# A change to a kernel

A Trainium2 kernel in Tile. Each change is traced through the code before it is run; then its result is given, and at the end why.

## The inputs

From the reference program:

~~~python
D_MODEL = 1024
BATCH = 1
SEQ = 1024
DEPTH = 1
HEAD_DIM = 64
N_HEADS = 8
N_KV_HEADS = 2
GQA_GROUP = N_HEADS // N_KV_HEADS
ATTN_WIDTH = N_HEADS * HEAD_DIM
KV_WIDTH = N_KV_HEADS * HEAD_DIM
CONV_WIDTH = D_MODEL - ATTN_WIDTH
MIX_WIDTH = ATTN_WIDTH + CONV_WIDTH
IN_WIDTH = ATTN_WIDTH + 2 * KV_WIDTH + 2 * CONV_WIDTH
WINDOW = 128
BLOCK = 128
CONV_KERNEL = 31
NUM_BUCKETS = 32
MAX_DISTANCE = 128
D_FF = 4 * D_MODEL
EPS = 1e-6
NEG = -1e30
kernel_name = "hymba_conformer_swa_sink_hybrid"
_first_inputs = setup_inputs
_narrow_inputs = setup_inputs
~~~

The reference program's inputs, by name, type and shape:

~~~text
x: float32 [1, 1024, 1024]
rel_bias: float32 [32, 8]
norm_mix_g: float32 [1, 1024]
w_in: float32 [1, 1024, 1792]
q_norm_g: float32 [1, 64]
k_norm_g: float32 [1, 64]
sinks: float32 [1, 8]
conv_w: float32 [1, 31, 512]
conv_b: float32 [1, 512]
conv_ln_g: float32 [1, 512]
conv_ln_b: float32 [1, 512]
attn_out_g: float32 [1, 512]
conv_out_g: float32 [1, 512]
w_out: float32 [1, 1024, 1024]
norm_mlp_g: float32 [1, 1024]
w_mlp_up: float32 [1, 1024, 4096]
w_mlp_down: float32 [1, 4096, 1024]
~~~

## The kernel

This version passes the check below.

~~~python
import math
from contextlib import ExitStack
import numpy as np
import concourse.bacc as bacc
import concourse.bass as bass
import concourse.tile as tile
from concourse import mybir
from concourse.bass_utils import run_bass_kernel_spmd
from concourse.masks import make_identity
F32 = mybir.dt.float32
F32R = mybir.dt.float32r
AF = mybir.ActivationFunctionType
ALU = mybir.AluOpType
AX = mybir.AxisListType
P = 128
T = 1024
D = 1024
KC = D // P
HT = 512
NB = T // P
DFF = 4096
NF = DFF // P
TAPS = 31
PAD = TAPS - 1
CC = 512
NCT = CC // P
EPS = 1e-6
NEG = -1e30
FC = 2
POOL_EVERY = 100
BOOST = 1500
LAG_C = 4
N0 = 1
ORDER = "u1,u2,u3,k,q0,v,q1,q2,q3"
SCHED = "16,u,2,u,2,u,1,u,1,L,u,1,u,1,u,u,u,u,u,u,2,u,1,u,1,u,1,u,1,u,1,u,1,u,1,u"
LANES = "00,20,01,21;10,30,11,31"
LO0 = "pool"
LO1 = "vector"
PV_NMIX, PV_NMLP, PV_CW, PV_CB, PV_LG, PV_LB, PV_AG, PV_CG, PV_QG, PV_KG, PV_SINK, PV_N = (
    0, 8, 16, 140, 144, 148, 152, 156, 160, 161, 162, 170)
class Builder:
    def __init__(self, ctx, tc, io):
        self.tc = tc
        self.nc = tc.nc
        self.io = io
        e = ctx.enter_context
        self.cp = e(tc.tile_pool(name="cp", bufs=1))
        self.wp = e(tc.tile_pool(name="wp", bufs=3))
        self.ap = e(tc.tile_pool(name="ap", bufs=16))
        self.mp = e(tc.tile_pool(name="mp", bufs=1))
        self.sp = e(tc.tile_pool(name="sp", bufs=2))
        self.ps = e(tc.tile_pool(name="ps", bufs=1, space=bass.MemoryType.PSUM))
        self.dp = e(tc.tile_pool(name="dp", bufs=1, space=bass.MemoryType.DRAM))
        self.uid = 0
        self.y = {}
        self.conv_last = {}
    def nm(self, s):
        self.uid += 1
        return f"{s}_{self.uid}"
    def psum(self, tag):
        n = {"mm": 3, "sc": 2, "tr": 2, "o": 1}[tag]
        return self.ps.tile([P, 512], F32, tag=tag, name=self.nm(tag), bufs=n)
    def a4(self, dtype, name, shape=(P, 1024)):
        return self.ap.tile(list(shape), dtype, tag="a", name=self.nm(name), bufs=16)
    def tmp(self, name, shape=(P, 1024), dtype=F32):
        return self.mp.tile(list(shape), dtype, tag="t", name=self.nm(name), bufs=8)
    def half(self, name, tag="sq", bufs=3):
        return self.sp.tile([P, HT], F32, tag=tag, name=self.nm(name), bufs=bufs)
    def small(self, name, cols, bufs=4):
        return self.sp.tile([P, cols], F32, tag=f"{name}_{cols}", name=self.nm(name), bufs=bufs)
    def dma(self, out, in_):
        self.nc.sync.dma_start(out, in_)
    def chain(self, gens):
        for g in gens:
            for _ in g:
                yield True
    def run(self, gen):
        for _ in gen:
            self.flush()
    def flush(self):
        while self.bg_step(1):
            pass
    def bg_step(self, n):
        for _ in range(n):
            if not self.bg:
                return False
            with self.tc.high_priority(BOOST):
                if next(self.bg[0], None) is None:
                    self.bg.pop(0)
        return True
    def load_w(self, src):
        raw = self.wp.tile([P, 1024], F32, tag="raw", name=self.nm("raw"), bufs=3)
        self.dma(raw, src)
        return raw
    def split_w(self, raw, eng, down=False):
        nc = self.nc
        if down:
            hi, lo = self.a4(F32R, "dh"), self.a4(F32R, "dl")
            nc.scalar.copy(hi, raw)
            eng.tensor_tensor(lo, raw, hi.bitcast(F32), ALU.subtract)
            return hi, lo
        hi = self.wp.tile([P, 1024], F32R, tag="hi", name=self.nm("whi"), bufs=2)
        lo = self.wp.tile([P, 1024], F32R, tag="lo", name=self.nm("wlo"), bufs=2)
        nc.scalar.copy(hi, raw)
        eng.tensor_tensor(lo, raw, hi.bitcast(F32), ALU.subtract)
        return hi, lo
    def plan_w(self, seq):
        self.wseq = seq
        self.wraw = []
        self.wsp = []
    def load_to(self, k):
        while len(self.wraw) < min(k + 1, len(self.wseq)):
            self.wraw.append(self.load_w(self.wseq[len(self.wraw)][0]))
    def split_to(self, k):
        while len(self.wsp) < min(k + 1, len(self.wseq)):
            i = len(self.wsp)
            self.load_to(i)
            self.wsp.append(self.split_w(self.wraw[i], *self.wseq[i][1:]))
    def next_w(self, ahead=1):
        k = self.wk
        self.wk += 1
        self.split_to(k)
        self.load_to(k + 3)
        self.split_to(k + ahead)
        return self.wsp[k]
    def mm3k(self, ps, w, x, kc, first, last):
        nc = self.nc
        ws = slice(kc * P, (kc + 1) * P)
        xh, xl = x
        nc.tensor.matmul(ps, w[0][:, ws], xh, start=first, stop=False)
        nc.tensor.matmul(ps, w[0][:, ws], xl, start=False, stop=False)
        nc.tensor.matmul(ps, w[1][:, ws], xh, start=False, stop=last)
    def mm3(self, ps, w, xs):
        for kc, x in enumerate(xs):
            self.mm3k(ps, w, x, kc, kc == 0, kc == len(xs) - 1)
    def rsqrt(self, out, in_, scale, cols):
        nc = self.nc
        t = self.small("rs", cols)
        nc.vector.tensor_scalar(t, in_, scale, EPS, ALU.mult, ALU.add)
        nc.gpsimd.tensor_tensor(out, t, self.mhalf[:, :cols], ALU.pow)
    def hs(self, h):
        return slice(h * HT, (h + 1) * HT)
    def build(self):
        nc, io = self.nc, self.io
        cp = self.cp
        self.pv = cp.tile([P, PV_N], F32, tag="pv", name="pv")
        nc.scalar.dma_start(self.pv, io["pv"])
        wi, wo = io["w_in"], io["w_out"]
        pl, ve = nc.gpsimd, nc.vector
        names = ORDER.split(",")
        win = {"k": [12], "v": [13], **{f"q{j}": [8 + j] for j in range(4)}, **{f"u{j}": [2 * j, 2 * j + 1] for j in range(4)}}
        lo0, lo1 = ({"pool": pl, "vector": ve}[n] for n in (LO0, LO1))
        nch = NF // FC
        mlp_order = [(c, (0,)) for c in range(N0)] + [(c, (0, 1)) for c in range(N0, nch)] + [(c, (1,)) for c in range(N0)]
        def mw(c):
            return [e for f in range(c * FC, c * FC + FC) for e in ((io["w_up"][f], pl), (io["w_down"][f], pl, True))]
        self.plan_w([(wi[0], ve), (wi[1], ve)] + [(wi[i], pl) for n in names for i in win[n]]
                    + [(wo[m], lo0) for m in range(8)] + [w for c, _ in mlp_order[:N0] for w in mw(c)]
                    + [(wo[m], lo1) for m in range(8)] + [w for c, _ in mlp_order[N0:] for w in mw(c)])
        self.wk = 0
        self.load_to(0)
        self.xraw = []
        for kc in range(KC):
            raw = self.tmp("xraw")
            self.dma(raw, io["xT"][kc * P:(kc + 1) * P, :])
            self.xraw.append(raw)
        self.load_to(2)
        self.ones = cp.tile([P, P], F32, tag="ones", name="ones")
        nc.vector.memset(self.ones, 1.0)
        self.mhalf = cp.tile([P, 16], F32, tag="mhalf", name="mhalf")
        nc.vector.memset(self.mhalf, -0.5)
        self.bones = cp.tile([P, 2], F32, tag="bones", name="bones")
        nc.vector.memset(self.bones, 0.0)
        nc.vector.memset(self.bones[0:64, 0:1], 1.0)
        nc.vector.memset(self.bones[64:128, 1:2], 1.0)
        self.ident = cp.tile([P, P], F32, tag="ident", name="ident")
        make_identity(nc, self.ident)
        warm = cp.tile([P, 1], F32, tag="warm", name="warm")
        nc.scalar.activation(warm, self.mhalf[:, 0:1], AF.Sigmoid)
        self.start()
        self.mix = {}
        self.bg = []
        self.rq_done = set()
        self.build_bias()
        self.qkv_begin()
        self.X = {}
        self.x1g = {}
        self.sumsq = {}
        self.exp_after = None
        self.last_exp = None
        make = {"k": lambda: self.qkv(4), "v": lambda: self.qkv(5), **{f"q{j}": (lambda j=j: self.qkv(j)) for j in range(4)},
                **{f"u{j}": (lambda j=j: self.ug(j)) for j in range(4)}}
        dense = [make[n]() for n in names]
        dense.append(self.out(0))
        for c, hh in mlp_order[:N0]:
            dense.append(self.chunk(c, hh, False))
        dense = self.chain(dense)
        units = [(j, 2 * h + i) for h in range(2) for j in range(4) for i in range(2)]
        st = {}
        n = len(units)
        i = 0
        for tok in SCHED.split(","):
            if tok == "L":
                self.bg.append(self.ln(0))
            elif tok != "u":
                for _ in range(int(tok)):
                    next(dense, None)
                    self.flush()
                continue
            else:
                with self.tc.high_priority(BOOST):
                    if 0 <= i - 1 < n:
                        self.attn_b(st[i - 1])
                    if 0 <= i - LAG_C < n:
                        self.attn_c(st[i - LAG_C])
                    if i < n:
                        st[i] = self.attn_a(*units[i])
                if i - LAG_C == n // 2 - 1:
                    self.bg.append(self.norm_attn(0))
                i += 1
            self.flush()
        assert i == n + LAG_C
        self.run(dense)
        self.bg.append(self.norm_attn(1))
        self.bg.append(self.ln(1))
        self.flush()
        for _ in self.out(1):
            pass
        k = N0
        for c, hh in mlp_order[N0:]:
            last = [h for h in hh if c == (nch - 1 if h == 0 or N0 == 0 else N0 - 1)]
            for _ in self.chunk(c, hh, True, last):
                pass
    def start(self):
        nc = self.nc
        self.hg = [None] * NCT
        self.split_to(0)
        w0 = self.wsp[0]
        self.xg = []
        pss = [self.psum("mm") for _ in range(2)]
        acc = [None, None]
        for kc in range(KC):
            raw = self.xraw[kc]
            hi, lo = self.a4(F32R, "xh"), self.a4(F32R, "xl")
            g = self.pv[:, PV_NMIX + kc:PV_NMIX + kc + 1]
            nc.scalar.activation(hi, raw, AF.Copy, scale=g)
            nc.vector.scalar_tensor_tensor(lo, raw, g, hi.bitcast(F32), ALU.mult, ALU.subtract)
            self.xg.append((hi, lo))
            for h in range(2):
                self.mm3k(pss[h], w0, (hi[:, self.hs(h)], lo[:, self.hs(h)]), kc, kc == 0, kc == KC - 1)
        self.split_to(1)
        w1 = self.wsp[1]
        self.load_to(3)
        rbc = self.cp.tile([P, 1024], F32, tag="rbc", name="rbc")
        for kc in range(KC):
            raw = self.xraw[kc]
            if kc == 0:
                nc.gpsimd.tensor_tensor(rbc, raw, raw, ALU.mult)
            elif kc < 3:
                nc.gpsimd.tensor_tensor(raw, raw, raw, ALU.mult)
                nc.gpsimd.tensor_tensor(rbc, rbc, raw, ALU.add)
            else:
                nc.scalar.square(raw, raw)
                if kc > 3:
                    nc.vector.tensor_tensor(self.xraw[3], self.xraw[3], raw, ALU.add)
        u, gs = self.hg_tile(0), []
        for h in range(2):
            nc.scalar.copy(u[:, self.hs(h)], pss[h])
        self.r = self.cp.tile([P, NB], F32, tag="r", name="r")
        self.rbc = rbc
        with self.tc.high_priority(BOOST):
            nc.vector.tensor_tensor(rbc, rbc, self.xraw[3], ALU.add)
            ps = self.psum("o")
            for b in range(NB):
                bs = slice(b * P, (b + 1) * P)
                nc.tensor.matmul(ps[:, b:b + 1], rbc[:, bs], self.ones[:, 0:1], start=True, stop=True)
            self.rsqrt(self.r, ps[:, :NB], 1.0 / D, NB)
            for h in range(2):
                nc.scalar.copy(rbc[:, self.hs(h)], self.bcast_ps(self.r[:, 4 * h:4 * h + 4]))
        for h in range(2):
            ps = self.psum("mm")
            self.mm3(ps, w1, self.xsl(h))
            g = self.half("g", "xr", 2)
            gs.append(g)
            nc.scalar.copy(g, ps)
        self.wk = 2
        self.split_to(2)
        with self.tc.high_priority(BOOST):
            self.hglu(0, u, gs, nc.vector)
    def xsl(self, h):
        return [(a[:, self.hs(h)], b[:, self.hs(h)]) for a, b in self.xg]
    def bcast_ps(self, col):
        ps = self.psum("tr")
        for i in range(4):
            self.nc.tensor.matmul(ps[:, i * P:(i + 1) * P], col[:, i:i + 1].broadcast_to([P, P]), self.ident,
                                  start=True, stop=True)
        return ps
    def hg_tile(self, ct):
        hg = self.mp.tile([P, PAD + T], F32, tag="hg", name=self.nm("hg"), bufs=4)
        self.nc.gpsimd.memset(hg[:, 0:PAD], 0.0)
        self.hg[ct] = hg
        return hg[:, PAD:PAD + T]
    def hglu(self, ct, u, gs, eng):
        nc = self.nc
        for h in range(2):
            cs = self.hs(h)
            g = gs[h]
            eng.tensor_tensor(g, g, self.rbc[:, cs], ALU.mult)
            nc.scalar.activation(g, g, AF.Sigmoid)
            eng.tensor_tensor(u[:, cs], u[:, cs], self.rbc[:, cs], ALU.mult)
            eng.tensor_tensor(u[:, cs], u[:, cs], g, ALU.mult)
        self.ready = getattr(self, "ready", set()) | {f"{ct}0", f"{ct}1"}
        for lane in LANES.split(";"):
            for name in lane.split(","):
                if name not in self.ready:
                    break
                if name not in self.conv_last:
                    self.conv(int(name[0]), int(name[1]))
    def ug(self, ct):
        nc = self.nc
        u, gs = self.hg_tile(ct), []
        for i in range(2):
            w = self.next_w()
            for h in range(2):
                ps = self.psum("mm")
                self.mm3(ps, w, self.xsl(h))
                if i == 0:
                    t = u[:, self.hs(h)]
                else:
                    t = self.half("g", "xr", 2)
                    gs.append(t)
                nc.scalar.copy(t, ps)
                if i == 1 and h == 1:
                    self.hglu(ct, u, gs, nc.gpsimd)
                yield True
    def conv(self, ct, h):
        nc = self.nc
        name = f"{ct}{h}"
        lane = next(ln.split(",") for ln in LANES.split(";") if name in ln)
        i = lane.index(name)
        p0 = self.tc.cur_priority
        self.tc.cur_priority = 100000 + i * 1000
        y = self.mp.tile([P, HT], F32, tag="y", name=self.nm("y"), bufs=8)
        self.y[ct, h] = y
        for k in range(TAPS):
            src = self.hg[ct][:, h * HT + k:h * HT + k + HT]
            w = self.pv[:, PV_CW + ct * TAPS + k:PV_CW + ct * TAPS + k + 1]
            if k == 0:
                with ExitStack() as es:
                    if i:
                        es.enter_context(self.tc.issue_after(self.conv_last[lane[i - 1]]))
                    nc.vector.tensor_scalar(y, src, w, self.pv[:, PV_CB + ct:PV_CB + ct + 1], ALU.mult, ALU.add)
            else:
                op = nc.vector.scalar_tensor_tensor(y, src, w, y, ALU.mult, ALU.add)
        self.conv_last[name] = op.ins
        self.tc.cur_priority = p0
    def qkv_begin(self):
        nc = self.nc
        self.Q = [self.mp.tile([P, 4, HT], F32, tag="Q", name=self.nm("Q"), bufs=2) for _ in range(2)]
        self.kh = self.mp.tile([P, 1024], F32, tag="f", name="kh", bufs=4)
        self.vraw = self.tmp("vraw")
        self.rq = self.cp.tile([P, 4, NB, 2], F32, tag="rq", name="rq")
        self.rk = self.cp.tile([P, NB, 2], F32, tag="rk", name="rk")
        self.r2 = self.cp.tile([P, NB, 2], F32, tag="r2", name="r2")
        rb = self.r.unsqueeze(2).broadcast_to([P, NB, 2])
        nc.vector.tensor_tensor(self.r2, rb, rb, ALU.mult)
    def qkv(self, j):
        nc = self.nc
        w = self.next_w()
        sqs = []
        for h in range(2):
            cs = self.hs(h)
            ps = self.psum("mm")
            self.mm3(ps, w, self.xsl(h))
            dst = self.Q[h][:, j] if j < 4 else (self.kh[:, cs] if j == 4 else self.vraw[:, cs])
            nc.scalar.copy(dst, ps)
            if j != 5:
                sq = self.half("sq")
                nc.scalar.square(sq, ps)
                sqs.append(sq)
            if h == 1:
                self.bg.append(self.v_tok() if j == 5 else self.qk_stats(j, sqs))
            yield True
    def qk_stats(self, j, sqs):
        nc = self.nc
        st = self.psum("tr")
        for b in range(NB):
            i = b % 4
            nc.tensor.matmul(st[:, 2 * b:2 * b + 2], sqs[b // 4][:, i * P:(i + 1) * P], self.bones, start=True, stop=True)
        stv = st[:, :2 * NB].rearrange("p (b g) -> p b g", g=2)
        t = self.small("qst", 2 * NB, 2)
        tv = t.rearrange("p (b g) -> p b g", g=2)
        nc.vector.tensor_tensor(tv, stv, self.r2, ALU.mult)
        nc.vector.tensor_scalar(t, t, 1.0 / 64, EPS, ALU.mult, ALU.add)
        nc.gpsimd.tensor_tensor(t, t, self.mhalf, ALU.pow)
        yield True
        rb = self.r.unsqueeze(2).broadcast_to([P, NB, 2])
        if j < 4:
            nc.vector.scalar_tensor_tensor(self.rq[:, j], tv, 1.0 / math.sqrt(64.0), rb, ALU.mult, ALU.mult)
            self.rq_done.add(j)
            return
        nc.vector.tensor_tensor(self.rk, tv, rb, ALU.mult)
        for h in range(2):
            ps = self.psum("tr")
            cols = self.half("kc")
            nc.vector.tensor_copy(cols.rearrange("p (b g d) -> p b g d", b=4, g=2),
                                  self.rk[:, 4 * h:4 * h + 4, :].unsqueeze(3).broadcast_to([P, 4, 2, 64]))
            for i in range(4):
                nc.tensor.matmul(ps[:, i * P:(i + 1) * P], cols[:, i * P:(i + 1) * P], self.ident, start=True, stop=True)
            yield True
            cs = self.hs(h)
            nc.vector.scalar_tensor_tensor(self.kh[:, cs], self.kh[:, cs], self.qkg, ps, ALU.mult, ALU.mult)
    def v_tok(self):
        nc = self.nc
        self.v = self.mp.tile([P, NB, P], F32, tag="f", name="v", bufs=4)
        for h in range(2):
            ps = self.psum("tr")
            for i in range(4):
                b = 4 * h + i
                nc.tensor.transpose(ps[:, i * P:(i + 1) * P], self.vraw[:, b * P:(b + 1) * P], self.ident)
            for i in range(4):
                b = 4 * h + i
                nc.scalar.activation(self.v[:, b, :], ps[:, i * P:(i + 1) * P], AF.Copy, scale=self.r[:, b:b + 1])
            yield True
    def build_bias(self):
        nc, io = self.nc, self.io
        self.qkg = self.cp.tile([P, 1], F32, tag="qkg", name="qkg")
        self.nsink = self.cp.tile([P, 4, 2, 2], F32, tag="nsink", name="nsink")
        sk = self.pv[:, PV_SINK:PV_SINK + 8].rearrange("p (g j) -> p j g", g=2)
        for b2 in range(2):
            nc.vector.tensor_scalar(self.nsink[:, :, b2, :], sk, -1.0, None, ALU.mult)
        nc.vector.tensor_tensor(self.qkg, self.pv[:, PV_QG:PV_QG + 1], self.pv[:, PV_KG:PV_KG + 1], ALU.mult)
        rb = self.cp.tile([32, 8], F32, tag="rb", name="rb")
        b1 = self.half("rb")
        oh, e = b1[0:32, 0:128], b1[0:8, 128:512]
        nc.scalar.dma_start(rb, io["rel_bias"])
        nc.scalar.dma_start(oh, io["onehot"])
        ps = self.psum("o")
        nc.tensor.matmul(ps[0:8, 0:P], rb, oh, start=True, stop=True)
        nc.vector.memset(e, NEG)
        nc.vector.tensor_copy(e[:, 128:256], ps[0:8, 0:P])
        scr = self.dp.tile([8, P, 384], F32, name="escr")
        nc.scalar.dma_start(scr, e.unsqueeze(1).broadcast_to([8, P, 384]))
        self.bias = []
        for g in range(2):
            bt = self.mp.tile([P, 4, 256], F32, tag="f", name=self.nm("bias"), bufs=4)
            base = scr[4 * g:4 * g + 4]
            src = bass.AP(base.tensor, base.offset + 127, [[383, P], [P * 384, 4], [1, 256]])
            nc.scalar.dma_start(bt, src)
            self.bias.append(bt)
    def attn_a(self, j, bp):
        nc = self.nc
        u = dict(j=j, bp=bp)
        u["s"] = s = self.tmp("s", (P, 4, 256))
        u["mx"] = mx = self.small("mx", 4)
        for g in range(2):
            gp = slice(64 * g, 64 * g + 64)
            psv = self.psum("sc").rearrange("p (b w) -> p b w", b=2)
            for b2 in range(2):
                b = 2 * bp + b2
                W = P if b == 0 else 2 * P
                k0 = (b + 1) * P - W
                nc.tensor.matmul(psv[:, b2, 256 - W:], self.Q[b // 4][gp, j, b % 4 * P:(b % 4 + 1) * P], self.kh[gp, k0:k0 + W],
                                 start=True, stop=True)
            for b2 in range(2):
                b = 2 * bp + b2
                W = P if b == 0 else 2 * P
                sl = s[:, 2 * b2 + g, 256 - W:]
                nc.scalar.activation(sl, psv[:, b2, 256 - W:], AF.Copy, scale=self.rq[:, j, b, g:g + 1])
                nc.vector.tensor_tensor_reduce(sl, sl, self.bias[g][:, j, 256 - W:], 1.0, NEG,
                                               ALU.add, ALU.max, mx[:, 2 * b2 + g:2 * b2 + g + 1])
        return u
    def attn_b(self, u):
        nc = self.nc
        s, j, bp = u["s"], u["j"], u["bp"]
        ns = self.nsink[:, j].rearrange("p b g -> p (b g)")
        nm, es, den, rd = (self.small(x, 4) for x in ("nm", "es", "den", "rd"))
        nc.vector.scalar_tensor_tensor(nm, u["mx"], -1.0, ns, ALU.mult, ALU.min)
        nc.vector.tensor_tensor(es, nm, ns, ALU.subtract)
        for i in range(4):
            lo = P if bp == 0 and i < 2 else 0
            with ExitStack() as c:
                if self.exp_after is not None:
                    c.enter_context(self.tc.issue_after(self.exp_after))
                nc.scalar.activation(s[:, i, lo:], s[:, i, lo:], AF.Exp, bias=nm[:, i:i + 1], accum_out=den[:, i:i + 1])
        self.last_exp = nc.scalar.activation(es, es, AF.Exp).ins
        nc.vector.tensor_tensor(den, den, es, ALU.add)
        nc.vector.reciprocal(rd, den)
        if bp == 0:
            nc.gpsimd.tensor_tensor(s[:, 0:2, P:], s[:, 0:2, P:], rd[:, 0:2].unsqueeze(2).broadcast_to([P, 2, P]), ALU.mult)
            nc.gpsimd.tensor_tensor(s[:, 2:4, :], s[:, 2:4, :], rd[:, 2:4].unsqueeze(2).broadcast_to([P, 2, 256]), ALU.mult)
        else:
            nc.gpsimd.tensor_tensor(s, s, rd.unsqueeze(2).broadcast_to([P, 4, 256]), ALU.mult)
    def attn_c(self, u):
        nc = self.nc
        s, j, bp = u["s"], u["j"], u["bp"]
        po = self.psum("o")
        pT = self.tmp("pT", (P, 2, HT))
        for c in range(2):
            ps = self.psum("tr")
            i0 = 2 if bp == 0 and c == 0 else 0
            for i in range(i0, 4):
                nc.tensor.transpose(ps[:, i * P:(i + 1) * P], s[:, i, c * P:(c + 1) * P], self.ident)
            nc.scalar.copy(pT[:, c, i0 * P:], ps[:, i0 * P:])
        for b2 in range(2):
            b = 2 * bp + b2
            for g in range(2):
                gp = slice(64 * g, 64 * g + 64)
                i = 2 * b2 + g
                c0 = 1 if b == 0 else 0
                for c in range(c0, 2):
                    nc.tensor.matmul(po[gp, b2 * P:(b2 + 1) * P], self.v[:, b - 1 + c, gp], pT[:, c, i * P:(i + 1) * P],
                                     start=c == c0, stop=c == 1)
        nc.scalar.copy(self.Q[bp // 2][:, j, bp % 2 * 256:(bp % 2 + 1) * 256], po[:, :2 * P])
    def norm_half(self, h, srcs, goff, kc0):
        nc = self.nc
        acc = self.half("nacc")
        for j, s in enumerate(srcs):
            if j == 0:
                nc.scalar.square(acc, s)
            else:
                sq = self.half("sq")
                nc.scalar.square(sq, s)
                nc.vector.tensor_tensor(acc, acc, sq, ALU.add)
        yield True
        ps = self.psum("tr")
        for i in range(4):
            nc.tensor.matmul(ps[:, i:i + 1], acc[:, i * P:(i + 1) * P], self.ones[:, 0:1], start=True, stop=True)
        rc = self.small("rc", 4)
        self.rsqrt(rc, ps[:, 0:4], 1.0 / 512, 4)
        yield True
        rb = self.bcast_ps(rc)
        for j, s in enumerate(srcs):
            nc.vector.scalar_tensor_tensor(s, s, self.pv[:, goff + j:goff + j + 1], rb, ALU.mult, ALU.mult)
            mt = self.a4(F32R, "mix", (P, 2, HT))
            self.mix[kc0 + j, h] = (mt[:, 0, :], mt[:, 1, :])
            nc.scalar.copy(mt[:, 0, :], s)
            nc.gpsimd.tensor_tensor(mt[:, 1, :], s, mt[:, 0, :].bitcast(F32), ALU.subtract)
        yield True
    def norm_attn(self, h):
        return self.norm_half(h, [self.Q[h][:, j] for j in range(4)], PV_AG, 0)
    def ln(self, h):
        nc = self.nc
        zs = []
        for i in range(4):
            if i % 2 == 0:
                zt = self.tmp("z", (P, 2, CC))
            ps = self.psum("mm")
            for ct in range(NCT):
                nc.tensor.transpose(ps[:, ct * P:(ct + 1) * P], self.y[ct, h][:, i * P:(i + 1) * P], self.ident)
            st = self.small("bn", 6)
            nc.vector.bn_stats(st, ps)
            mv = self.small("mv", 2)
            nc.vector.bn_aggr(mv, st)
            rs = self.small("rs1", 1)
            self.rsqrt(rs, mv[:, 1:2], 1.0, 1)
            nc.vector.tensor_scalar(zt[:, i % 2, :], ps, mv[:, 0:1], rs, ALU.subtract, ALU.mult)
            zs.append(zt[:, i % 2, :])
            yield True
        cts = []
        for ct in range(NCT):
            ps = self.psum("mm")
            for i in range(4):
                nc.tensor.transpose(ps[:, i * P:(i + 1) * P], zs[i][:, ct * P:(ct + 1) * P], self.ident)
            c = self.y[ct, h]
            with ExitStack() as es:
                if self.last_exp is not None:
                    es.enter_context(self.tc.issue_after(self.last_exp))
                silu = nc.scalar.activation(c, ps, AF.Silu, scale=self.pv[:, PV_LG + ct:PV_LG + ct + 1],
                                            bias=self.pv[:, PV_LB + ct:PV_LB + ct + 1]).ins
            if ct == NCT - 1:
                self.exp_after = silu
            cts.append(c)
            if ct % 2 == 1:
                yield True
        yield from self.norm_half(h, cts, PV_CG, 4)
    def out(self, h):
        nc = self.nc
        xq = self.mp.tile([P, 4, HT], F32, tag="Q", name=self.nm("Xq"), bufs=2)
        acc = self.rbc[:, self.hs(h)]
        for m in range(KC):
            w = self.next_w()
            xr = self.half("xr", "xr", 2)
            self.dma(xr, self.io["xT"][m * P:(m + 1) * P, self.hs(h)])
            ps = self.psum("mm")
            self.mm3(ps, w, [self.mix[kc, h] for kc in range(KC)])
            X = xq[:, m] if m < 4 else self.mp.tile([P, HT], F32, tag="y", name=self.nm("X"), bufs=8)
            self.X[m, h] = X
            nc.vector.tensor_tensor(X, ps, xr, ALU.add)
            if h == 0:
                xx = self.a4(F32R, "x1g", (P, 2, HT))
            else:
                xx = self.mp.tile([P, 2, HT], F32R, tag="hg" if m < 4 else "f", name=self.nm("x1g"), bufs=4)
            hi, lo = xx[:, 0], xx[:, 1]
            self.x1g[m, h] = (hi, lo)
            g = self.pv[:, PV_NMLP + m:PV_NMLP + m + 1]
            nc.scalar.activation(hi, X, AF.Copy, scale=g)
            nc.vector.scalar_tensor_tensor(lo, X, g, hi.bitcast(F32), ALU.mult, ALU.subtract)
            if m == 0:
                nc.scalar.square(acc, X)
            else:
                sq = self.half("sq")
                nc.scalar.square(sq, X)
                nc.gpsimd.tensor_tensor(acc, acc, sq, ALU.add)
            if m == KC - 1:
                self.sumsq[h] = acc
                self.x1_norm(h)
            yield True
    def x1_norm(self, h):
        nc = self.nc
        acc = self.sumsq[h]
        ps = self.psum("o")
        nc.tensor.matmul(ps, self.ones, acc, start=True, stop=True)
        nc.vector.tensor_scalar(acc, ps, 1.0 / D, EPS, ALU.mult, ALU.add)
        for m in range(KC):
            nc.gpsimd.tensor_tensor(self.X[m, h], self.X[m, h], acc, ALU.mult)
        nc.vector.reciprocal(acc, acc)
    def chunk(self, c, hh, full, last=()):
        nc, io = self.nc, self.io
        wd, at = [], {}
        for f in range(FC):
            w = self.next_w(2 if full else 1)
            wd.append(self.next_w(1))
            for h in hh:
                t = self.tmp("at", (P, 2, HT), F32R)
                at[f, h] = (t[:, 0], t[:, 1])
                ps = self.psum("mm")
                self.mm3(ps, w, [self.x1g[m, h] for m in range(KC)])
                r = self.half("rl")
                nc.scalar.activation(r, ps, AF.Relu)
                a = self.half("a", "xr", 2)
                nc.scalar.square(a, r)
                nc.scalar.copy(t[:, 0], a)
                nc.vector.tensor_tensor(t[:, 1], a, t[:, 0].bitcast(F32), ALU.subtract)
                yield True
        for h in hh:
            cs = self.hs(h)
            for m in range(KC):
                ps = self.psum(("tr", "sc")[m % 2] if full else "mm")
                for f in range(FC):
                    self.mm3k(ps, wd[f], at[f, h], m, f == 0, f == FC - 1)
                X = self.X[m, h]
                nc.vector.tensor_tensor(X, ps, X, ALU.add)
                if h in last:
                    nc.vector.tensor_tensor(X, X, self.rbc[:, cs], ALU.mult)
                    self.dma(io["outT"][m * P:(m + 1) * P, cs], X)
                if m % 4 == 3:
                    yield True
def _bucket(n):
    n = np.asarray(n)
    large = 16 + (np.log(np.maximum(n, 1) / 16) / np.log(128 / 16) * 16).astype(np.int32)
    large = np.minimum(large, 31)
    return np.where(n < 16, n, large).astype(np.int32)
def kernel(x, rel_bias, norm_mix_g, w_in, q_norm_g, k_norm_g, sinks, conv_w, conv_b,
           conv_ln_g, conv_ln_b, attn_out_g, conv_out_g, w_out, norm_mlp_g, w_mlp_up, w_mlp_down):
    a = np.asarray
    x = a(x)
    xT = np.ascontiguousarray(x[0].T)
    def tiles(w, n):
        return np.ascontiguousarray(w.reshape(KC, P, n, P).transpose(2, 1, 0, 3).reshape(n, P, KC * P))
    pair = np.concatenate([np.concatenate([np.arange(j * 64, j * 64 + 64), np.arange((4 + j) * 64, (4 + j) * 64 + 64)])
                           for j in range(4)])
    cols = []
    for ct in range(4):
        cols += [768 + ct * P + np.arange(P), 1280 + ct * P + np.arange(P)]
    cols = np.concatenate(cols + [pair, 512 + np.arange(256)])
    w_in_t = tiles(a(w_in)[0][:, cols], 14)
    w_out0 = a(w_out)[0]
    w_out_t = tiles(np.concatenate([w_out0[:512][pair], w_out0[512:]]), 8)
    w_up_t = tiles(a(w_mlp_up)[0], NF)
    w_dn_t = np.ascontiguousarray(a(w_mlp_down)[0].reshape(NF, P, D))
    def col(v):
        return a(v)[0].reshape(-1, P).T
    cw = a(conv_w)[0].T.reshape(4, P, TAPS).transpose(1, 0, 2).reshape(P, 4 * TAPS)
    pv = np.ascontiguousarray(np.concatenate([
        col(norm_mix_g), col(norm_mlp_g), cw, col(conv_b), col(conv_ln_g), col(conv_ln_b),
        a(attn_out_g)[0][pair].reshape(4, P).T, col(conv_out_g),
        np.concatenate([a(q_norm_g)[0]] * 2)[:, None], np.concatenate([a(k_norm_g)[0]] * 2)[:, None],
        np.broadcast_to(a(sinks)[0], (P, 8))], axis=1))
    onehot = np.zeros((32, P), np.float32)
    onehot[_bucket(127 - np.arange(P)), np.arange(P)] = 1.0
    ins = {"xT": xT, "w_in": w_in_t, "w_out": w_out_t, "w_up": w_up_t, "w_down": w_dn_t, "pv": pv,
           "rel_bias": np.ascontiguousarray(a(rel_bias)), "onehot": onehot}
    nc = bacc.Bacc("TRN2", target_bir_lowering=False, num_devices=1)
    io = {n: nc.dram_tensor(n, v.shape, mybir.dt.from_np(v.dtype), kind="ExternalInput").ap() for n, v in ins.items()}
    io["outT"] = nc.dram_tensor("outT", (D, T), F32, kind="ExternalOutput").ap()
    with tile.TileContext(nc, schedule_with_timeline_sim=True) as tc, ExitStack() as ctx:
        bld = Builder(ctx, tc, io)
        bld.build()
    nc.compile()
    r = run_bass_kernel_spmd(nc, [ins], core_ids=[0])
    return np.ascontiguousarray(r.results[0]["outT"].T)[None]
~~~

## The check

Each version is built for the chip and then run in the instruction-level simulator with its race detector on. The run must end, and the outputs must be finite and agree with the reference within bounds. A version can fail by a data race, a semaphore race, a deadlock, NaN or inf, wrong values, a read of memory that it has not written, or a refusal by the build. The simulator fills memory that was never written with NaN and refuses most reads of bytes that still belong to an earlier tile. Tile gives a tile its slot at its first write; tiles of one tag take their slots in the order in which the code first writes them, while other ready work may be reordered; a deadlock over slots is found when the kernel is built.

## Change 1, to the kernel above

~~~diff
--- before.py
+++ after.py
@@ -29,10 +29,12 @@
 FC = 2
 POOL_EVERY = 100
 BOOST = 1500
+LAG_B = 1
 LAG_C = 4
+UNITS = "00,01,10,11,20,21,30,31,02,03,12,13,22,23,32,33"
 N0 = 1
 ORDER = "u1,u2,u3,k,q0,v,q1,q2,q3"
-SCHED = "16,u,2,u,2,u,1,u,1,L,u,1,u,1,u,u,u,u,u,u,2,u,1,u,1,u,1,u,1,u,1,u,1,u,1,u"
+SCHED = "16d u 2d u 2d u d u d u d u d u u u u u L0 u N0 2d u d u d u d u d u d u d u d u N1 L1"
 LANES = "00,20,01,21;10,30,11,31"
 LO0 = "pool"
 LO1 = "vector"
@@ -194,43 +196,35 @@
         dense.append(self.out(0))
         for c, hh in mlp_order[:N0]:
             dense.append(self.chunk(c, hh, False))
+        dense.append(self.out(1))
+        for c, hh in mlp_order[N0:]:
+            last = [h for h in hh if c == (nch - 1 if h == 0 or N0 == 0 else N0 - 1)]
+            dense.append(self.chunk(c, hh, True, last))
         dense = self.chain(dense)
-        units = [(j, 2 * h + i) for h in range(2) for j in range(4) for i in range(2)]
+        units = [(int(a[0]), int(a[1])) for a in UNITS.split(",")]
         st = {}
         n = len(units)
         i = 0
-        for tok in SCHED.split(","):
-            if tok == "L":
-                self.bg.append(self.ln(0))
-            elif tok != "u":
-                for _ in range(int(tok)):
-                    next(dense, None)
+        for tok in SCHED.split():
+            if tok[0] in "LN":
+                self.bg.append((self.ln if tok[0] == "L" else self.norm_attn)(int(tok[1])))
+                self.flush()
+            elif tok[-1] == "d":
+                for _ in range(int(tok[:-1] or 1)):
+                    next(dense)
                     self.flush()
-                continue
             else:
                 with self.tc.high_priority(BOOST):
-                    if 0 <= i - 1 < n:
-                        self.attn_b(st[i - 1])
+                    if 0 <= i - LAG_B < n:
+                        self.attn_b(st[i - LAG_B])
                     if 0 <= i - LAG_C < n:
                         self.attn_c(st[i - LAG_C])
                     if i < n:
                         st[i] = self.attn_a(*units[i])
-                if i - LAG_C == n // 2 - 1:
-                    self.bg.append(self.norm_attn(0))
                 i += 1
-            self.flush()
-        assert i == n + LAG_C
-        self.run(dense)
-        self.bg.append(self.norm_attn(1))
-        self.bg.append(self.ln(1))
-        self.flush()
-        for _ in self.out(1):
+        assert i >= n + LAG_C
+        for _ in dense:
             pass
-        k = N0
-        for c, hh in mlp_order[N0:]:
-            last = [h for h in hh if c == (nch - 1 if h == 0 or N0 == 0 else N0 - 1)]
-            for _ in self.chunk(c, hh, True, last):
-                pass
     def start(self):
         nc = self.nc
         self.hg = [None] * NCT
~~~

### Trace

1. The hunks in order.
 - Constants: `LAG_B = 1`, `UNITS` and a new `SCHED` string. They touch only the order of emission.
 - `dense` now also holds `self.out(1)` and the chunks from `mlp_order[N0:]`.
 - `units` is parsed from `UNITS`.
 - Token loop: `L0`, `N0`, `N1` and `L1` append `ln` or `norm_attn` and flush at once. `d` tokens call `next(dense)` without a default. `u` tokens no longer flush.
 - The automatic `norm_attn(0)` and the tail are removed. The tail ran `self.run(dense)`, then `norm_attn(1)`, `ln(1)`, `out(1)` and the chunks. Its place is taken by `for _ in dense: pass`.

2. Units. The old comprehension gives (0,0),(0,1),(1,0),(1,1),...,(3,1),(0,2),(0,3),...,(3,3). `UNITS` reads 00,01,10,11,20,21,30,31,02,03,...,33, so the list is identical. `LAG_B` equals the old literal 1.

3. Count of tokens.
 - `u` tokens: three by the third `u`, four more in `d u d u d u d u` (7), four bare (11), one after `L0` (12), and eight from `2d u` to the last (20). So i ends at 20 and `assert i >= n + LAG_C` holds with 16+4.
 - `d` before `L0`: 16+2+2+1+1+1+1 = 24. The first generators yield 3×4 (`u1..u3`) + 6×2 (`k,q0,v,q1,q2,q3`) = 24. All projections are therefore out.
 - `d` after `N0`: 2+7 = 9, and far more yields remain, so `next(dense)` does not raise StopIteration.

4. Does attention ever read a Q chunk too early? The first unit comes after 16 `d`: 12 for u, 2 for k, 2 for q0. `qk_stats` was flushed in the `d` loop. `attn_c` for unit 0 comes at the fifth `u`, after 16+2+2+1+1 = 22 `d`; v was finished at 18. Units 2, 4 and 6 (q1, q2, q3) come at i = 2, 4 and 6, after 20, 22 and 24 `d`. All are written first, and the counts close it.

5. `L0` sits after `u` number 11. `ln(0)` reads `self.y[ct, 0]`. `hglu` emits `conv` as the names of a lane become ready, and all eight are out after `u3`. Silu is placed behind `last_exp`, here the Exp of unit 9, and later Exps over `s` are placed behind `exp_after`. The chain runs conv → ln → silu → Exp of unit 10. Convolutions read only `hg` and `pv`, so no edge returns. In tag `t`, after i=10 the `s` tiles of units 7 to 10 are live; with two `z` tiles that makes 6 of 8. This closes.

6. `N0` follows the `u` with i=11, whose `attn_c` takes unit 7, the last with bp below 2. `Q[0]` is complete, and the old condition `i - LAG_C == n // 2 - 1` fired at the same i. `out(0)` then finds `self.mix[kc, 0]` for kc 0..7: kc 0..3 from `N0`, kc 4..7 from `L0`. The Python keys exist.

7. Where does the dense stream stand at `N1 L1`? Of the 9 `d`, eight are the yields of `out(0)`. The ninth ends `out(0)` and enters `chunk(0, (0,), False)`, stopping at its first yield with f=0. The old tail ran `self.run(dense)` before `norm_attn(1)`, which finished chunk 0. In the new code the f=1 half and the down projection of chunk 0 are written after `norm_attn(1)` and `ln(1)`. The tags need a count.

8. Tag `a` has 16 slots (`bufs=16`). First writes in code order from `out(0)` on:
 - 8 `mix` tiles for h=0 (one `mt` per j, 4 per `norm_half`, two calls);
 - 8 `x1g` tiles in `out(0)`, from `xx = self.a4(F32R, "x1g", (P, 2, HT))`. That fills 16. The 16 `xh`/`xl` tiles were last read by the projections and are free.
 - Chunk 0, f=0: `self.next_w(1)` takes `w_up[0]`, and `split_to(k + 1)` splits `w_down[0]` with `down=True`, so `hi, lo = self.a4(F32R, "dh"), self.a4(F32R, "dl")` takes 2 slots. These come from the h=0 `mix` tiles, free once `out(0)` has run its last `mm3`. The second `next_w(1)` splits `w_up[1]`, which uses tags `hi` and `lo`.
 At the first yield, live: 8 `x1g` + 2 = 10.

9. Next in order come `N1`, with 4 `mix` tiles (14 live), and `L1`, with 4 more. The first two of those bring the total to 16. The third, `self.mix[6, 1]`, needs a seventeenth slot unless something is released. Can any of the sixteen be released?
 - `x1g` h=0: `self.mm3(ps, w, [self.x1g[m, h] for m in range(KC)])` runs with h=0 in every chunk from 0 to 15, so these eight live almost to the end. The later chunks also follow `out(1)` in weight order, and that needs the mixes.
 - `dh`/`dl` of `w_down[0]`: read by `self.mm3k(ps, wd[f], at[f, h], m, f == 0, f == FC - 1)` for m=0..7. Between m=0 and m=7 of f=0 stand the f=1 matmuls, which accumulate in the same PSUM tile and need `wd[1]`, the split of `w_down[1]`. That split takes two `a` tiles first written, in code order, after all eight h=1 `mix` tiles. It cannot take slots before `mix[6, 1]` and `mix[7, 1]` have theirs.
 - The six h=1 `mix` tiles already placed: `out(1)` reads `[self.mix[kc, h] for kc in range(KC)]` for each m. The group for m=0 already needs `mix[6, 1]`, and a slot is free only after m=7.
 So `mix[6, 1]` waits for a slot of `w_down[0]`, its last read waits for `w_down[1]`, and that waits behind `mix[6, 1]`. The cycle is closed.

10. Could reordering break it? Tiles of one tag are first written in code order, so `w_down[1]` cannot overtake. `bg` priority does not alter the count. Could the count itself be wrong, given the passing version? There chunk 0 is complete before `norm_attn(1)`, so both down splits are dead: 8 `x1g` + 8 `mix` = 16, an exact fit. The last `next_w(1)` of chunk 0 splits `wo[0]`, which is not an `a` tile. The new order adds exactly the two tiles of `w_down[0]`, giving 18 against 16.

11. Remaining places. Tag `t` at `N1 L1`: all `s` and `pT` tiles are dead after unit 15; one `at` and two `z` remain, 3 of 8. `wseq` order still matches: up0, down0, up1, down1, then `wo` for h=1. Data in `Q[1]` is complete at `N1`, since `attn_c` of unit 15 is at i=19. No wrong value arises from these.

12. Weighing. The schedule counts, data order and weight order all hold. The one fault is the 16-slot tag `a`, over-subscribed by two tiles with a cyclic release, and it holds on every schedule that keeps the tag's write order. It is met when slots are assigned, before any simulation, so a deadlock over slots found by the build is the forecast.

Verdict before the run: it deadlocks (chance of passing: 4 in 100).

### Result

The version deadlocked.

~~~text
DeadlockException: Deadlock detected!
Tile whi_546_3151 (needed by I-3153, InstTensorCopy from kernel.py::106) is waiting for a slot of tag 'hi' of pool 'wp' (bufs=2); all of that tag's slots are held by whi_524_3010, whi_540_3113.
Tile raw_545_3149 (needed by I-3150, InstDMACopy from kernel.py::74) is waiting for a slot of tag 'raw' of pool 'wp' (bufs=3); all of that tag's slots are held by raw_456_2771, raw_523_3008, raw_539_3111.
Tile mm_533_3070 (needed by I-3071, InstMatmult from kernel.py::132) is waiting for a slot of tag 'mm' of pool 'ps' (bufs=3); all of that tag's slots are held by mm_530_3046, mm_531_3054, mm_532_3062.
Tile mix_518_2995 (needed by I-2996, InstTensorCopy from kernel.py::531) is waiting for a slot of tag 'a' of pool 'ap' (bufs=16); all of that tag's slots are held by dh_457_2773, dl_458_2774, mix_478_2864, mix_479_2868, mix_480_2872, mix_481_2876, mix_516_2987, mix_517_2991, x1g_337_2176, x1g_343_2214, x1g_362_2307, x1g_381_2400, x1g_401_2494, x1g_421_2588, x1g_437_2666, x1g_449_2730.
Tile xr_555_3195 (needed by I-3196, InstDMACopy from kernel.py::74) is waiting for a slot of tag 'xr' of pool 'sp' (bufs=2); all of that tag's slots are held by xr_542_3117, xr_548_3155.
If the tiles on a line above must be live at the same time, raise bufs= for their tag or give some of them another tag.
  line 681, in kernel: with tile.TileContext(nc, schedule_with_timeline_sim=True) as tc, ExitStack() as ctx:
~~~

## Trying a fix

Step 9 found this: `mix_518` is its `mix[6, 1]`, and `dh_457` and `dl_458`, beside eight `x1g` and six `mix` tiles, are the split of `w_down[0]`. Three more dense steps before `N1` end chunk 0; a fourth would enter `out(1)` without its `mix` keys.

~~~diff
--- before.py
+++ after.py
@@ -35,5 +35,5 @@
 N0 = 1
 ORDER = "u1,u2,u3,k,q0,v,q1,q2,q3"
-SCHED = "16d u 2d u 2d u d u d u d u d u u u u u L0 u N0 2d u d u d u d u d u d u d u d u N1 L1"
+SCHED = "16d u 2d u 2d u d u d u d u d u u u u u L0 u N0 2d u d u d u d u d u d u d u d u 3d N1 L1"
 LANES = "00,20,01,21;10,30,11,31"
 LO0 = "pool"
~~~

After `N0` the stream now gives 12 yields: eight of `out(0)` and four of chunk 0, the last at m=7. Both down splits are then dead before `N1`, so tag `a` needs 8 `x1g` plus 8 `mix`, exactly 16. Weight order is unchanged. The remaining risk is the later `L0`, whose slots and Exp ordering the deadlock may have hidden; its count in tag `t` fits, so a pass is likely. Chance of passing: 92 in 100.

The patched version passed the check.

The pass confirms that the pause point was the fault and that the later `L0` hides no second one; it was not run on a chip. The patch cures the deadlock. It gives up writing the rest of chunk 0 after `N1 L1`, much as `self.run(dense)` did. By the code, the f=1 yield alone would write `w_down[1]` early enough. No other place needs mending.

## Why change 1 failed

The rule that decides is the one stated in the check: tiles of one tag are first written in code order. Where the inserted work needs more slots of a tag than can come free without the rest of the dense stream, enough of the tiles still held at the pause to cover the shortfall must therefore be released without needing a tile of the same tag written after the inserted work. Before the change `self.run(dense)` emptied the stream, chunk 0 included, ahead of `norm_attn(1)`, so the exact fit of tag `a` held. The `mm` line belongs to the cycle: `mm_530` to `mm_532` are m=0 to m=2 of the down projection of chunk 0, whose f=1 matmuls wait for `w_down[1]`, so the last read of `w_down[0]` at m=7 is not reached. The `raw`, `hi` and `xr` lines are likely consequences, since they are gone with the same patch.

On a chip. The build stops while the instructions are being ordered, so no program exists and nothing reaches a chip.

The trace in hindsight. Steps 7 to 9 decided it, and the holder list bears out their count.
Step 5 is false in one phrase: "Convolutions read only `hg` and `pv`". Each tap after the first also reads `y`, in `scalar_tensor_tensor(y, src, w, y, ALU.mult, ALU.add)`. The conclusion there is unaffected, since `y` comes from the same convolution.
Step 8 lists the eight `mix` tiles of h=0 under "from `out(0)` on", but `L0` and `N0` write them before `out(0)`. Its count is unaffected.
The counts of step 3 hold: 20 `u`, and 24 and 9 `d`. The patched version keeps the order that steps 4 to 6 describe and passes, which bears out what they conclude about `L0` and `N0`.

To carry over. When a schedule string moves work between the yields of a generator, count the live tiles of each shared tag at the pause point together with those that the inserted work writes. Where they exceed the slots, check whether a held tile's last read needs a tile of the same tag that is first written after the inserted work.
